# A change to a kernel

A Trainium2 kernel in Tile. Each change is traced through the code before it is run; then its result is given, and at the end why.

## The inputs

From the reference program:

~~~python
D_MODEL = 1024
BATCH = 1
SEQ = 512
DEPTH = 1
D_MIX = D_MODEL
ATTN_WIDTH = D_MIX // 2
HEAD_DIM = 64
N_HEADS = ATTN_WIDTH // HEAD_DIM
CONV_WIDTH = D_MIX - ATTN_WIDTH
CONV_GROUPS = CONV_WIDTH // HEAD_DIM
CONV_K = 31
D_IN = 3 * ATTN_WIDTH + N_HEADS + 2 * CONV_WIDTH
D_FF = int(math.ceil((8 * D_MODEL / 3) / 256) * 256)
Q_BLOCK = 128
N_MOD = 6
EPS = 1e-6
DEPTH_2 = 2
N_A_LAYERS = DEPTH_2 // 2
N_B_LAYERS = DEPTH_2 - N_A_LAYERS
M_EXPAND = 2
M_D_INNER = M_EXPAND * D_MODEL
M_HEADDIM = 64
M_HEADS = M_D_INNER // M_HEADDIM
M_GROUPS = 4
M_D_STATE = 128
M_D_CONV = 4
M_CHUNK = 128
M_CONV_DIM = M_D_INNER + 2 * M_GROUPS * M_D_STATE
M_IN_DIM = 2 * M_D_INNER + 2 * M_GROUPS * M_D_STATE + M_HEADS
SB_HEAD_DIM = 64
SB_HEADS = D_MODEL // SB_HEAD_DIM
SB_WIDTH = SB_HEADS * SB_HEAD_DIM
SB_BLOCK = 128
_drawn_inputs = setup_inputs
def setup_inputs(seed=0):
    out = dict(first_inputs(seed))
    for name, value in second_inputs(seed + 1).items():
        if name != "x":
            out[name + "_2"] = value
    return out
def setup_inputs(seed=0):
    import zlib
    import numpy as np
    out = dict(_drawn_inputs(seed))
    spreads = {}
    factors = {'conv_b': 8.0,
     'conv_ln_g': 3.706,
     'conv_ln_b': 8.0,
     'mix_pre_g': 2.847,
     'mix_post_g': 3.576,
     'ffn_pre_g': 2.721,
     'ffn_post_g': 4.053,
     'ada_b': 3.491,
     'ada_b_2': 4.789,
     'norm_g_2': 2.669,
     'm_conv_b_2': 8.0,
     'm_d_2': 11.914,
     'm_norm_g_2': 4.145,
     'kv_ada_b_2': 8.0,
     'kv_norm_g_2': 8.0}
    for name, (base, spread) in spreads.items():
        noise = np.random.default_rng([zlib.crc32(name.encode()), seed]).standard_normal(out[name].shape)
        drawn = base * np.exp(spread * noise) if base else spread * noise
        out[name] = __import__('jax').numpy.asarray(drawn.astype(out[name].dtype))
    for name, factor in factors.items():
        out[name] = (out[name] * factor).astype(out[name].dtype)
    return out
~~~

## The kernel

This version passes the check below. Parts that the changes do not touch are left out, as marked.

~~~python
from contextlib import ExitStack
from itertools import zip_longest
import concourse.bass as bass
import concourse.tile as tile
from concourse import mybir
from concourse._compat import with_exitstack
F32 = mybir.dt.float32
F32R = mybir.dt.float32r
I32 = mybir.dt.int32
BF16 = mybir.dt.bfloat16
AF = mybir.ActivationFunctionType
ALU = mybir.AluOpType
AX = mybir.AxisListType
P = 128
S = 512
D = 1024
NT = S // P
KD = D // P
EPS = 1e-6
# ... lines 20 to 25 stand in the diff
    def __init__(self, w, k0, nk, c0, nc, big=False):
        self.src = w[k0 * P : (k0 + nk) * P, c0 : c0 + nc].rearrange("(k p) c -> p k c", p=P)
        self.nk, self.nc, self.big = nk, nc, big
        self.parts = None
class Sums:
    def __init__(self, w, k, c0, f):
        self.src = w[k * P : (k + 1) * P, c0 : c0 + D].rearrange("(k p) c -> p k c", p=P)
        self.nk, self.nc, self.f = 1, D, f
class Raw:
    def __init__(self, w, k0, nk, c0, nc):
        self.src = w[k0 * P : (k0 + nk) * P, c0 : c0 + nc].rearrange("(k p) c -> p k c", p=P)
        self.nk, self.nc = nk, nc
class Out:
    def __init__(self, b, w, ktiles, acts, big=()):
        self.b, self.acts, self.ktiles = b, acts, ktiles
        self.units = [b.add(Unit(w, k, 1, 0, D, big=i in big)) for i, k in enumerate(ktiles)]
# ... lines 42 to 44 left out
    def split(self, p):
        nc = self.b.nc
        sp = self.sp[p] = self.b.big(F32R)
        for i in (0, 1):
            a = self.acts(self.ktiles[2 * p + i])
            nc.scalar.copy(sp[:, i, :], a)
            nc.vector.tensor_tensor(sp[:, 2 + i, :], a, sp[:, i, :].bitcast(F32), ALU.subtract)
    def steps(self, ts, ks, ahead=()):
        ahead = list(ahead)
        def step(t, hf, i):
            b = self.b
            if t not in self.pss:
                self.pss[t] = [b.psum("pa" if t < 2 else "ps") for _ in range(2)]
            if i // 2 not in self.sp:
                self.split(i // 2)
            wh, wl = b.take(self.units[i])
            if ahead and ahead[0] not in self.sp:
                self.split(ahead.pop(0))
            sp, j = self.sp[i // 2], i % 2
            tb, cs = slice(t * P, (t + 1) * P), slice(hf * 512, hf * 512 + 512)
            b.mm3(self.pss[t][hf], sp[:, j, tb], sp[:, 2 + j, tb], wh[:, 0, cs], wl[:, 0, cs], i == 0, i == self.n - 1)
            if t == NT - 1 and hf == 1:
                b.drop(self.units[i])
        return [lambda t=t, hf=hf, i=i: step(t, hf, i) for t in ts for hf in (0, 1) for i in ks]
    def rest(self, i0):
        steps = []
        for i in range(i0, self.n - 2, 2):
            steps += self.steps(range(NT), (i, i + 1), (i // 2 + 1,))
        return steps
class Body:
    def __init__(self, ctx, tc, A, out):
# ... lines 76 to 78 left out
        self.rawp = pool("rawp", NRAW)
        self.whip = pool("whip", NRING)
        self.wlop = pool("wlop", NRING)
        self.bp = pool("bp", 2)
# ... lines 83 to 85 left out
        self.junkp = pool("junkp", 1)
        self.ps = pool("ps", 4, space=bass.MemoryType.PSUM)
        self.uid = 0
        self.lo_n = 0
        self.lo_pool = (1, 2)
# ... lines 91 to 96 stand in the diff
            e = str(i.engine)
            if e in prev:
                self.tc.add_manual_dep(i, prev[e].name, mybir.DependencyInfo(
                    mybir.DependencyClass.NoSync, mybir.DependencyReason.DATA), reason="order")
            prev[e] = i
    def run(self, *lists):
        order = [((i + 0.5) / len(l), n, f) for n, l in enumerate(lists) for i, f in enumerate(l)]
        for _, _, f in sorted(order, key=lambda o: o[:2]):
            f()
            self.pump()
# ... lines 107 to 109 left out
    def psum(self, tag="ps"):
        return self.ps.tile([P, 512], F32, tag=tag, name=self.nm(tag))
    def w512(self, dt=F32):
        return self.wk.tile([P, 512], dt, tag="w512", name=self.nm("w"))
    def big(self, dt=F32):
        return self.lp.tile([P, 4, 512], dt, tag="big", name=self.nm("b"))
# ... lines 116 to 118 left out
    def add(self, u):
        self.plan.append(u)
        if isinstance(u, Unit):
            n = self.rate
            self.plan += self.sums[:n]
            self.sums = self.sums[n:]
        return u
    def load(self, upto=None):
        while self.nload < (len(self.plan) if upto is None else upto) and self.nraw < NRAW:
            u = self.plan[self.nload]
            t = self.rawp.tile([P, 1024], F32, tag="raw", name=self.nm("raw"))
            u.raw = t[:, : u.nk * u.nc]
            self.nc.sync.dma_start(u.raw.rearrange("p (k c) -> p k c", k=u.nk), u.src)
            self.nload += 1
            self.nraw += 1
    def split(self, u):
        nc = self.nc
        n = u.nk * u.nc
        if u.big:
            b = self.big(F32R).rearrange("p a b -> p (a b)")
# ... lines 139 to 143 left out
        nc.scalar.copy(hi[:, :n], u.raw)
# ... lines 145 to 148 left out
        r = lambda t: t[:, :n].rearrange("p (k c) -> p k c", k=u.nk)
        u.parts = r(hi), r(lo)
    def advance(self):
        if self.nsplit == len(self.plan):
            return False
        u = self.plan[self.nsplit]
        if isinstance(u, Raw) or (isinstance(u, Unit) and not u.big and self.ring == NRING):
            return False
        self.load()
        self.nsplit += 1
        self.nraw -= 1
        if isinstance(u, Sums):
            u.f(u.raw)
        else:
# ... lines 163 to 170 stand in the diff
        self.load()
        return u.parts
    def take_raw(self, u):
        assert self.plan[self.nsplit] is u, "the plan's order"
        self.load()
        self.nsplit += 1
        return u.raw.rearrange("p (k c) -> p k c", k=u.nk)
    def drop_raw(self):
        self.nraw -= 1
    def drop(self, *us):
        self.ring -= sum(not u.big for u in us)
    def mm3(self, ps, lh, ll, rh, rl, first, last):
        mm = self.nc.tensor.matmul
        mm(ps, lhsT=lh, rhs=rh, start=first, stop=False)
        mm(ps, lhsT=lh, rhs=rl, start=False, stop=False)
        mm(ps, lhsT=ll, rhs=rh, start=False, stop=last)
    def proj_f(self, w, c0, ncol, act, evac):
        steps = []
        for u0 in range(0, ncol, 256):
            un = min(256, ncol - u0)
            kk = 4 if un > 128 else KD
            units = [self.add(Unit(w, k0, kk, c0 + u0, un)) for k0 in range(0, KD, kk)]
            for j0 in range(0, un, P):
                box = []
                def step(k, j0=j0, m=min(P, un - j0), kk=kk, un=un, u0=u0, units=units, box=box):
                    if k == 0:
                        box.append(self.psum("pa"))
                    wh, wl = self.take(units[k // kk])
                    a = act()
                    self.mm3(box[0][:m, :], wh[:, k % kk, j0 : j0 + m], wl[:, k % kk, j0 : j0 + m],
                             a[0][k // 4][:, k % 4, :], a[1][k // 4][:, k % 4, :], k == 0, k == KD - 1)
                    if j0 + m == un and k % kk == kk - 1:
                        self.drop(units[k // kk])
                    if k == KD - 1:
                        evac((u0 + j0) // P, box[0])
                steps += [lambda k=k, f=step: f(k) for k in range(KD)]
        return steps
    def proj_t(self, w, c0, act, evac, first=False):
        units = [self.add(Unit(w, k0, 2, c0, 512, big=first and k0 < 4)) for k0 in range(0, KD, 2)]
        pss = {}
        def step(t, k):
            if k == 0:
                pss[t] = self.psum("pa")
            a = act()
            wh, wl = self.take(units[k // 2])
            tb = slice(t * P, (t + 1) * P)
            self.mm3(pss[t], a[0][k // 4][:, k % 4, tb], a[1][k // 4][:, k % 4, tb], wh[:, k % 2, :], wl[:, k % 2, :],
                     k == 0, k == KD - 1)
            if t == NT - 1 and k % 2 == 1:
                self.drop(units[k // 2])
            if k == KD - 1:
                evac(t, pss[t])
        if first:
            return [[lambda t=t, k=k: step(t, k) for k in range(KD)] for t in range(NT)]
        return [lambda t=t, k=k + i: step(t, k) for k in range(0, KD, 2) for t in range(NT) for i in (0, 1)]
    def consts(self):
# ... lines 227 to 234 left out
        self.ones = t([P, P], F32, "ones")
# ... lines 236 to 254 left out
        nc.gpsimd.affine_select(out=self.U, in_=self.ones, pattern=[[1, P]], base=0, channel_multiplier=-1,
# ... lines 256 to 264 left out
    def rows_to_cols(self, rows, name):
# ... lines 266 to 273 left out
        def f():
            ps = self.psum()
# ... lines 276 to 278 left out
    def bcast_row(self, row):
        t = self.bp.tile([P, D], F32, tag="bc", name=self.nm("bc"))
        self.nc.sync.dma_start(t, row.partition_broadcast(P))
        return t
    def ada_sums(self, w, c0, c, fin):
        nc = self.nc
        box = {}
        def step(k):
            def f(raw):
                if k == 0:
                    box["a"] = self.bp.tile([P, D], F32, tag="bc", name=self.nm("acc"))
                acc, ck = box["a"], c[:, k : k + 1]
                if k == 0:
                    nc.vector.tensor_scalar(acc, raw, ck, None, ALU.mult)
# ... lines 293 to 299 stand in the diff
        nc = self.nc
        def fin(acc):
            ps = self.psum()
            for j in range(KD):
                nc.tensor.matmul(ps[:, j : j + 1], lhsT=acc[:, j * P : (j + 1) * P], rhs=self.ones[:, 0:1],
                                 start=True, stop=True)
            g = self.cp.tile([P, KD], F32, name=name, tag=name)
            b = self.v[bias]
            if gain is None:
                nc.vector.tensor_tensor(g, ps[:, :KD], b, ALU.add)
            else:
                nc.vector.scalar_tensor_tensor(g, ps[:, :KD], 1.0, b, ALU.add, ALU.add)
                nc.vector.tensor_tensor(g, g, self.v[gain], ALU.mult)
            self.mods[name] = g
        return self.ada_sums(w, c0, c, fin)
    def ada_row(self, w, c0, brow, grow, c, name):
# ... lines 316 to 338 stand in the diff
        box = {}
        def step(hf, k0, u):
            hs = slice(hf * 512, hf * 512 + 512)
            def f():
                if hf == 0 and k0 == 0:
                    box["G"] = self.bcast_row(grow)
                if k0 == 0:
                    box["ps"] = self.psum("pa")
                    box["b"] = self.w512()
                    nc.sync.dma_start(box["b"][0:1, :], brow[:, hs])
                raw = self.take_raw(u)
                ps = box["ps"]
                for k in (0, 1):
                    nc.tensor.matmul(ps, lhsT=c[:, k0 + k : k0 + k + 1].to_broadcast([P, P]), rhs=raw[:, k, :],
                                     start=k0 + k == 0, stop=False)
                self.drop_raw()
                if k0 == KD - 2:
                    nc.tensor.matmul(ps, lhsT=self.ones[0:1, :], rhs=box["b"][0:1, :], start=False, stop=True)
                    g = box["G"][:, hs]
                    nc.vector.tensor_tensor(g, ps, g, ALU.mult)
                    self.mods[name] = box["G"]
            return f
        return [[step(hf, k0, self.add(Raw(w, k0, 2, c0 + hf * 512, 512))) for k0 in range(0, KD, 2)]
                for hf in (0, 1)]
# ... lines 363 to 365 left out
    def rstd2(self, a, b, y):
        nc = self.nc
        e, m, q, r, u = (self.small() for _ in range(5))
        return [
            lambda: nc.vector.tensor_scalar(e, a, EPS, None, ALU.add),
            lambda: nc.scalar.activation(q, b, AF.Sqrt, bias=e),
            lambda: nc.vector.tensor_scalar(m, b, e, 0.5, ALU.add, ALU.mult),
# ... lines 373 to 376 left out
    def rsqrt(self, m, new):
# ... lines 378 to 380 left out
        nc.vector.tensor_scalar(y.bitcast(I32), i.bitcast(I32), -1, 0x5F3759DF, ALU.mult, ALU.add)
# ... lines 382 to 389 left out
    def block(self, t, pss, gate, norm, mod=None, h=None, keep=None):
# ... lines 391 to 393 left out
        hs = [slice(0, 512), slice(512, 1024)]
# ... lines 395 to 430 left out
        def f():
            G, Sh = (self.mods[n] for n in mod)
# ... lines 433 to 449 left out
    def boundary(self, out, gate, norm, mod, h, first, keep=None):
# ... lines 451 to 468 left out
    def log1p_exp(self, x, n):
# ... lines 470 to 479 left out
        for d in (15.0, 13.0, 11.0, 9.0, 7.0, 5.0, 3.0):
            nc.vector.scalar_tensor_tensor(p, p, 1.0 / d, q, ALU.add, ALU.mult)
        nc.vector.scalar_tensor_tensor(p, p, 1.0, s, ALU.add, ALU.mult)
        nc.vector.tensor_scalar(p, p, 2.0, None, ALU.mult)
        return p
    def stack(self, hi, lo, src, r, scale=None):
        nc = self.nc
        if scale is None:
            nc.scalar.copy(hi, src[r : r + 64, :])
# ... lines 489 to 492 left out
    def stack_q(self, qs, src, e):
        h, l = slice(64 * e, 64 * e + 64), slice(64 - 64 * e, 128 - 64 * e)
        self.stack(qs[h, :], qs[l, :], src, 64 * e, 0.125)
    def stack_k(self, ks, kx, src, e):
        nc = self.nc
        h, l = slice(64 * e, 64 * e + 64), slice(64 - 64 * e, 128 - 64 * e)
        self.stack(ks[h, :], ks[l, :], src, 64 * e)
        nc.scalar.copy(kx[l, :], src[64 * e : 64 * e + 64, :])
        nc.vector.tensor_copy(kx[h, :], ks[l, :].bitcast(F32))
    def qk(self, ps, qs, ks, kx, t, mask, extra=None):
        nc = self.nc
        N = (t + 1) * P
        tb = slice(t * P, N)
        nc.tensor.matmul(ps[:, :N], lhsT=qs[:, tb], rhs=ks[:, :N], start=True, stop=False)
        nc.tensor.matmul(ps[:, tb], lhsT=self.identb, rhs=mask, start=False, stop=False)
        if extra is not None:
            nc.tensor.matmul(ps[:, :N], lhsT=extra[0], rhs=extra[1][:, :N], start=False, stop=False)
        nc.tensor.matmul(ps[:, :N], lhsT=qs[:, tb], rhs=kx[:, :N], start=False, stop=True)
# ... lines 511 to 513 left out
    def pv(self, Ps, v, c0, done, scale=None, tag="pa"):
        nc = self.nc
        box, pts = {}, {}
        def mms(t, e):
            po = box["po"]
            for s in range(t + 1):
                c = c0 + 64 * e
                nc.tensor.matmul(po[:, t * P + 64 * e : t * P + 64 * e + 64], lhsT=pts[t, e][:, s * P : (s + 1) * P],
                                 rhs=v[:, s, c : c + 64], start=s == 0, stop=s == t)
        def trans(t, e):
            if t == 0 and e == 0:
                box["po"] = self.psum(tag)
            N = (t + 1) * P
            ps = self.psum()
            p = Ps()[e][t]
            for s in range(t + 1):
                nc.tensor.transpose(ps[:, s * P : (s + 1) * P], p[:, s * P : (s + 1) * P], self.ident)
            pts[t, e] = self.w512()
            nc.scalar.copy(pts[t, e][:, :N], ps[:, :N])
        def out():
            o = box["o"] = self.w512()
            po = box["po"]
            if scale is None:
                nc.scalar.copy(o, po)
            else:
                nc.vector.tensor_tensor(o.rearrange("p (a d) -> p a d", d=64), po.rearrange("p (a d) -> p a d", d=64),
                                        scale().unsqueeze(2).to_broadcast([P, 8, 64]), ALU.mult)
        def back():
            o = box["o"]
            ps = self.psum()
            for t in range(NT):
                nc.tensor.transpose(ps[:, t * P : (t + 1) * P], o[:, t * P : (t + 1) * P], self.ident)
# ... lines 546 to 557 stand in the diff
        nc, A = self.nc, self.A
        w = A["w_in"][0]
        act = lambda: self.h
        h = self.h = self.new_h()
        got = {}
        keep = lambda n: lambda j, ps: got.__setitem__(n, ps)
        cu = []
        for k in range(KD):
            u = Unit(w, k, 1, 0, D)
            u.src = w[k * P : (k + 1) * P, 1544:2568].rearrange("(k p) (b c) -> p (k b) c", p=P, b=2)[:, :, 0:384]
            u.nk, u.nc = 2, 384
            cu.append(self.add(u))
        self.sums = (self.ada_cols(A["ada_w"][0], 4 * D, self.c1, "bG2", "gG2", "G2")
                     + self.ada_cols(A["ada_w"][0], 3 * D, self.c1, "bS2", None, "S2"))
        c3 = [self.proj_f(w, c0 + 3 * P, P, act, keep(n)) for n, c0 in (("val", 1544), ("gate", 2056))]
        v = []
        self.rate = 2
        pv = self.proj_t(w, 1024, act, lambda t, ps: nc.scalar.copy(v[0][:, t, :], ps))
        self.rate = 1
        pf = self.proj_f(w, 1536, 8, act, keep("f"))
        X, Y, Q = [], [], []
        for i in range(4):
            def eq(j, ps):
                X.append(self.big(F32R))
                if not Y:
                    Y.append(self.big(F32R))
                for e in (0, 1):
                    self.stack_q(X[-1][:, e, :], ps, e)
            def ek(j, ps, i=i):
                for e in (0, 1):
                    self.stack_k(X[-1][:, 2 + e, :], Y[0][:, 2 * (i % 2) + e, :], ps, e)
            Q.append((self.proj_f(w, i * P, P, act, eq), self.proj_f(w, 512 + i * P, P, act, ek)))
        g1 = self.ada_pe(A["ada_w"][0], 2 * D, A["ada_b"][:, 2 * D : 3 * D], A["mix_post_g"], self.c1, "g1")
        y, at = [], []
        out = Out(self, A["w_o"][0], [4, 5, 6, 7, 0, 1, 2, 3],
                  lambda k: at[0][:, k, :] if k < 4 else y[0][:, k - 4, :])
        assert not self.sums
        yield
        taps, ptaps = [], []
        y.append(self.big())
        us = self.big()
        yc = y[0]
        def conv(ct, val, gate):
            sg = self.w512()
            nc.scalar.activation(sg, gate, AF.Sigmoid)
            u = us[:, ct, :]
            nc.vector.tensor_tensor(u, val, sg, ALU.mult)
            def tap(d):
                wc = self.conv_w[:, (30 - d) * 4 + ct : (30 - d) * 4 + ct + 1]
                acc = yc[:, ct, d:]
                def f():
                    if d == 0:
                        nc.scalar.activation(acc, u, AF.Identity, scale=wc, bias=self.v_conv_b[:, ct : ct + 1])
                    elif ct < 3:
                        nc.vector.scalar_tensor_tensor(acc, u[:, : S - d], wc, acc, ALU.mult, ALU.add)
                    else:
                        p = self.w512()[:, : S - d]
                        nc.scalar.mul(p, u[:, : S - d], wc)
                        nc.gpsimd.tensor_tensor(acc, acc, p, ALU.add)
                return f
            tap(0)()
            return [tap(d) for d in range(1, 31)]
        def some(l, n):
            r, l[:n] = l[:n], []
            return r
        self.startup()
        acc = [self.psum("pa" if j < 4 else "ps") for j in range(6)]
        self.lo_pool = (1, 1)
        self.first_h(0)
        for k in range(KD):
# ... lines 628 to 630 left out
            for ct in range(3):
                if ct == 1 and side:
                    self.first_cols(k + 1, side)
                for b in range(2):
                    cs = slice(ct * P, ct * P + P)
                    self.mm3(acc[2 * ct + b], wh[:, b, cs], wl[:, b, cs], h[0][k // 4][:, k % 4, :],
                             h[1][k // 4][:, k % 4, :], k == 0, k == KD - 1)
            if k + 2 < KD:
                self.pump()
            if k == 4:
                self.later()
        self.rest()
        tp = [conv(ct, acc[2 * ct], acc[2 * ct + 1]) for ct in range(3)]
        taps += [t for z in zip(*tp) for t in z]
        self.run(c3[0] + c3[1], some(taps, 12))
        ptaps += conv(3, got["val"], got["gate"])
        self.lo_pool = (1, 2)
        v.append(self.big())
        self.run(pv, some(taps, 18), some(ptaps, 8))
        self.run(pf)
        f = self.w512()
        nc.scalar.activation(f[:8, :], got["f"][:8, :], AF.Identity, bias=self.b_f)
        hl = self.w512(F32R)
        nc.gpsimd.memset(hl.bitcast(F32), 0.0)
        lf = self.small_f = self.w512()[:, :32]
        def f1():
            ps = self.psum()
# ... lines 658 to 661 left out
        def f2():
            ps = self.psum()
            for c in range(NT):
                for b in range(c + 1):
                    nc.tensor.matmul(ps[:8, c * P : (c + 1) * P], lhsT=lf[:, 8 * b : 8 * b + 8],
                                     rhs=self.U if b == c else self.ones, start=b == 0, stop=b == c)
            nc.scalar.mul(hl[0:8, :], ps[:8, :], -1.0)
            nc.vector.scalar_tensor_tensor(hl[32:40, :], ps[:8, :], -1.0, hl[0:8, :].bitcast(F32),
                                           ALU.mult, ALU.subtract)
        self.run(Q[0][0][:4])
        f1()
        self.run(Q[0][0][4:] + Q[0][1][:4], some(taps, 5))
        f2()
        self.run(Q[0][1][4:], some(taps, 3), some(ptaps, 2))
        at.append(self.big())
        pr = {}
        def scores(i):
            pr[i] = Ps, rs, ri = self.probs(), self.small(8), self.small(8)
            def step(t, e):
                N = (t + 1) * P
                hh = 2 * i + e
                ps = self.psum()
                self.qk(ps, X[i][:, e, :], X[i][:, 2 + e, :], Y[0][:, 2 * (i % 2) + e, :], t, self.mask_le,
                        (self.E[:, hh : hh + 1].to_broadcast([P, P]), hl))
                nm = self.small()
                nc.vector.reduce_max(nm, ps[:, :N], AX.X, negate=True)
                nc.scalar.activation(Ps[e][t], ps[:, :N], AF.Exp, bias=nm,
                                     accum_out=rs[:, 2 * t + e : 2 * t + e + 1])
                if t == NT - 1 and e == 1:
                    nc.vector.reciprocal(ri, rs)
            return [lambda t=t, e=e: step(t, e) for t in range(NT) for e in (0, 1)]
        def attend(i, tag="pa"):
            return self.pv(lambda: pr[i][0], v[0], i * P,
                           lambda ps: nc.scalar.copy(at[0][:, i, :], ps), lambda: pr[i][2], tag)
        main = [q for i in range(1, 4) for q in Q[i]] + g1
        for i in range(4):
            self.run(main[2 * i], attend(i - 1) if i else [], some(taps, 8), some(ptaps, 3))
            self.run(main[2 * i + 1], scores(i), some(taps, 5), some(ptaps, 3))
        for t in taps + ptaps:
            t()
        box = {}
        def mean():
            mu = self.psum()
            for ct in range(4):
                nc.tensor.matmul(mu, lhsT=self.ones, rhs=yc[:, ct, :], start=ct == 0, stop=ct == 3)
            for ct in range(4):
                nc.vector.scalar_tensor_tensor(yc[:, ct, :], mu, -1.0 / 512.0, yc[:, ct, :], ALU.mult, ALU.add)
        def square(ct):
            sq = self.w512()
            nc.scalar.activation(sq, yc[:, ct, :], AF.Square)
            if ct == 0:
                box["var"] = self.psum()
            nc.tensor.matmul(box["var"], lhsT=self.ones, rhs=sq, start=ct == 0, stop=ct == 3)
        def factor():
            m = self.w512()
            nc.vector.tensor_scalar(m, box["var"], 1.0 / 512.0, EPS, ALU.mult, ALU.add)
            box["r"] = self.rsqrt(m, self.w512)
        def scale(ct):
            nc.vector.tensor_tensor(yc[:, ct, :], yc[:, ct, :], box["r"], ALU.mult)
            nc.scalar.activation(yc[:, ct, :], yc[:, ct, :], AF.Silu, scale=self.v_ln_g[:, ct : ct + 1],
                                 bias=self.v_ln_b[:, ct : ct + 1])
        ln = [mean] + [lambda ct=ct: square(ct) for ct in range(4)] + [factor]
        ln += [lambda ct=ct: scale(ct) for ct in range(4)]
        self.run(attend(3, "ps"), ln)
        self.run(out.steps((0, 1), range(4), (0, 1)))
        self.run(out.steps((2, 3), range(4), (2,)))
        self.run(out.rest(4))
        self.h = self.new_h()
        self.lo_pool = (1, 2)
        self.boundary(out, lambda: self.mods["g1"], True, ("G2", "S2"), act, self.first["ffn"])
    def ffn(self):
        nc, A = self.nc, self.A
# ... lines 734 to 741 left out
        def eut(t, ps):
            nc.vector.tensor_tensor(gt[t], ps, gt[t], ALU.mult)
            pt = self.psum()
            for j in range(4):
                nc.tensor.transpose(pt[:, j * P : (j + 1) * P], gt[t][:, j * P : (j + 1) * P], self.ident)
            nc.scalar.copy(g[0][:, :, t * P : (t + 1) * P], pt.rearrange("p (j c) -> p j c", j=4))
        self.first["ffn"] = self.proj_t(w, 0, act, egt, first=True)
        self.sums = (self.ada_row(A["ada_w"][0], 5 * D, A["ada_b"][:, 5 * D : 6 * D], A["ffn_post_g"], self.c1, "g2")
                     + self.ada_cols(a2[0], D, self.c2, "bGm", "gGm", "Gm")
                     + self.ada_cols(a2[0], 0, self.c2, "bSm", None, "Sm")
                     + self.ada_cols(kw, D, self.c2, "bGk", "gGk", "Gk")
                     + self.ada_cols(kw, 0, self.c2, "bSk", None, "Sk"))
        ut = self.proj_t(w, F, act, eut)
        main = []
        for u0 in range(512, F, 256):
# ... lines 757 to 760 left out
            def eu(j, ps, gs=gs, u0=u0):
                i = u0 // P + j
                if i // 4 == len(g):
                    g.append(self.big())
                nc.vector.tensor_tensor(g[i // 4][:, i % 4, :], ps, gs[j], ALU.mult)
            main += self.proj_f(w, u0, 256, act, eg) + self.proj_f(w, F + u0, 256, act, eu)
        out = Out(self, A["w_ffn_out"][0], list(range(F // P)), lambda k: g[k // 4][:, k % 4, :])
        assert not self.sums
        yield
        g.append(self.big())
        self.run(ut)
        self.run(main)
        self.run(out.rest(0))
        self.h = self.new_h()
        self.boundary(out, lambda: self.mods["g2"], True, ("Gm", "Sm"), act, self.first["mamba"])
    def mamba(self):
# ... lines 777 to 781 left out
        got, z, xsT, BC, yT = {}, {}, {}, [], []
# ... lines 783 to 789 left out
        def conv(idx, dst):
            def f(j, ps):
                i = idx + j
                cv = self.w512()
                nc.scalar.activation(cv, ps, AF.Identity, scale=mw()[:, 72 + i : 73 + i], bias=mb()[:, i : i + 1])
                for d in (1, 2, 3):
                    m = (3 - d) * 24 + i
                    nc.vector.scalar_tensor_tensor(cv[:, d:], ps[:, : S - d], mw()[:, m : m + 1], cv[:, d:],
                                                   ALU.mult, ALU.add)
                nc.scalar.activation(dst(j), cv, AF.Silu)
            return f
# ... lines 801 to 816 left out
        main = [pxbc(0)]
# ... lines 818 to 868 left out
        def ssd(g):
            box = {}
            B, C = lambda: BC[0][:, 2 * (g % 2), :], lambda: BC[0][:, 2 * (g % 2) + 1, :]
            hs = slice(8 * g, 8 * g + 8)
            q = lambda n, c: hb(QT[:, n, 32 * c + 8 * g : 32 * c + 8 * g + 8])
            cs_ = [slice(c * P, (c + 1) * P) for c in range(NT)]
            def scores():
                ps = self.psum()
                for cs in cs_:
                    nc.tensor.matmul(ps[:, cs], lhsT=B()[:, cs], rhs=C()[:, cs], start=True, stop=True)
                box["sc"] = self.w512()
                nc.scalar.copy(box["sc"], ps)
# ... lines 881 to 936 left out
            def gate(c):
# ... lines 938 to 950 left out
            def trans(c):
# ... lines 952 to 955 left out
                nc.scalar.copy(yT[g][:, :, cs_[c]], ps.rearrange("p (j c) -> p j c", j=4))
            L = lambda f, *a: lambda: f(*a)
            s = [scores, bt, L(xs, 0), L(state, 0)]
# ... lines 959 to 967 left out
            e = [L(gate, c) for c in range(NT)] + [factor, L(norm, 0)]
# ... lines 969 to 971 left out
        for g in range(3):
            s, e = ssd(g)
            self.run(main[g + 1], s + e)
        s, e = ssd(3)
        self.run(main[4], s)
        self.run(out.steps((0, 1), range(4), (0, 1)), e)
        self.run(out.steps((2, 3), range(4), (2,)))
        self.run(out.rest(4))
        self.h = self.new_h()
        self.xnT = [self.big(), self.big()]
        self.boundary(out, lambda: self.mods["gm"], False, ("Gk", "Sk"), act, self.first["sb"], lambda: self.xnT)
    def sb(self):
# ... lines 984 to 986 left out
        vs, ks, ots, X, Y, zt = [], [], [], [], [], {}
        def ev(hf):
            def f(t, ps):
                if t == 0:
                    vs.append(self.big())
                nc.scalar.copy(vs[hf][:, t, :], ps)
            return f
        def ek(j, ps):
            if j % 4 == 0:
                ks.append(self.big())
            nc.scalar.copy(ks[j // 4][:, j % 4, :], ps)
        self.first["sb"] = self.proj_t(kw, 1024, act, ev(0), first=True)
        self.sums = self.ada_row(A["ada_w_2"][1], 2 * D, A["ada_b_2"][1:2, 2 * D :], None, self.c2, "gs")
        pv1 = self.proj_t(kw, 1024 + 512, act, ev(1))
        pk = self.proj_f(kw, 0, D, act, ek)
        Q = []
        for i in range(8):
            def eq(j, ps, i=i):
                X.append(self.big(F32R))
                if not Y:
                    Y.append(self.big(F32R))
                for e in (0, 1):
                    self.stack_q(X[i][:, e, :], ps, e)
            def ez(j, ps, i=i):
                for e in (0, 1):
                    self.stack_k(X[i][:, 2 + e, :], Y[0][:, 2 * (i % 2) + e, :], ks[i // 4][:, i % 4, :], e)
                zt[i] = self.w512()
                nc.scalar.activation(zt[i], ps, AF.Sigmoid)
                nc.vector.tensor_tensor(zt[i], ps, zt[i], ALU.mult)
            Q.append((self.proj_f(qw, i * P, P, act, eq), self.proj_f(qw, D + i * P, P, act, ez)))
        out = Out(self, A["sb_out_w_2"][0], list(range(8)), lambda k: ots[k // 4][:, k % 4, :], big=(4, 5, 6, 7))
        assert not self.sums
        yield
        self.run(pv1)
        h4 = [[None, None], [None, None]]
        def mod(k):
            if k % 4 == 0:
                for i in (0, 1):
                    h4[i][k // 4] = self.big(F32R)
            g, s = self.mods["Gs"][:, k : k + 1], self.mods["Ss"][:, k : k + 1]
            y = self.w512()
            nc.scalar.activation(y, self.xnT[k // 4][:, k % 4, :], AF.Identity, scale=g, bias=s)
# ... lines 1029 to 1035 left out
        def scores(i):
            Ps = pr[i] = self.probs()
            def step(t, e):
                N = (t + 1) * P
                ps = self.psum()
                self.qk(ps, X[i][:, e, :], X[i][:, 2 + e, :], Y[0][:, 2 * (i % 2) + e, :], t, self.mask_lt)
                pr_, R = Ps[e][t], self.w512()
                nc.scalar.activation(R[:, :N], ps[:, :N], AF.Sigmoid, scale=-1.0)
                nc.scalar.activation(pr_, ps[:, :N], AF.Sigmoid)
                nc.vector.tensor_tensor_scan(R[:, 0:N][:, ::-1], R[:, 0:N][:, ::-1], R[:, 0:N][:, ::-1], 1.0,
                                             ALU.mult, ALU.bypass)
                nc.gpsimd.tensor_tensor(pr_[:, : N - 1], pr_[:, : N - 1], R[:, 1:N], ALU.mult)
            return [lambda t=t, e=e: step(t, e) for t in range(NT) for e in (0, 1)]
        def attend(i, tag="pa"):
            def done(ps):
                if i % 4 == 0:
                    ots.append(self.big())
                nc.vector.tensor_tensor(ots[i // 4][:, i % 4, :], ps, zt[i], ALU.mult)
            return self.pv(lambda: pr[i], vs[i // 4], i % 4 * P, done, None, tag)
        self.run(Q[0][0] + Q[0][1])
        for i in range(7):
            self.run(Q[i + 1][0], attend(i - 1) if i else [])
            self.run(Q[i + 1][1], scores(i))
        self.run(out.steps((0, 1), (0, 1)), attend(6))
        self.run(out.steps((0, 1), (2, 3)), scores(7))
        self.run(out.steps((0, 1), (4, 5)), attend(7, "ps"))
        gate = self.mods["gs"]
        fg = self.bcast_row(A["final_g_2"].unsqueeze(0))
        nc.scalar.activation(self.small(), self.ones[:, 0:1], AF.Sqrt, scale=0.0)
        def end(t):
            st = self.block(t, lambda: out.pss[t], lambda: gate, False)
# ... lines 1067 to 1071 left out
            for i in range(2):
                cs = slice(i * 512, i * 512 + 512)
# ... lines 1074 to 1076 left out
        self.run(out.steps((0,), (6, 7)))
        end(0)
        self.run(out.steps((1,), (6, 7)))
        end(1)
        self.run(out.steps((2,), range(8)))
        end(2)
        self.run(out.steps((3,), range(8)))
        end(3)
    def startup(self):
# ... lines 1086 to 1091 left out
        nc.scalar.dma_start(st[8:24, 0:P], rows(ab[:, 0 : 2 * D]))
# ... lines 1093 to 1096 left out
        def ada_raw(k):
            v = self.big().rearrange("p a (k c) -> p (a k) c", c=256)
            for b in (0, 1):
                nc.sync.dma_start(v[:, :, b * P : (b + 1) * P],
                                  aw[:, b * D + k * P : b * D + k * P + P].rearrange("(k p) c -> p k c", p=P))
# ... lines 1102 to 1107 left out
        ps = self.psum()
# ... lines 1109 to 1128 left out
        ps = self.psum()
# ... lines 1130 to 1132 left out
        nc.tensor.matmul(ps, lhsT=self.ones, rhs=dg, start=True, stop=True)
        nc.scalar.copy(R, ps)
        def first_sums(k):
# ... lines 1136 to 1138 left out
            acc = self.w512()[:, :256]
# ... lines 1140 to 1170 left out
        steps = []
# ... lines 1172 to 1231 left out
~~~

## The check

Each version is built for the chip and then run in the instruction-level simulator with its race detector on. The run must end, and the outputs must be finite and agree with the reference within bounds. A version can fail by a data race, a semaphore race, a deadlock, NaN or inf, wrong values, a read of memory that it has not written, or a refusal by the build. The simulator fills memory that was never written with NaN and refuses most reads of bytes that still belong to an earlier tile. Tile gives a tile its slot at its first write; tiles of one tag take their slots in the order in which the code first writes them, while other ready work may be reordered; a deadlock over slots is found when the kernel is built.

## Change 1, to the kernel above

~~~diff
--- before.py
+++ after.py
@@ -20,6 +20,7 @@
 NEG = -1.0e30
 NRAW = 3
 NRING = 4
+LAG = 3
 BOUNDARY = ("m0 a0 b0 c0 m1 a1 m2 n0 e0 c1 a2 r0 f0 m3 n1 e1 c2 a3 p0x r1 f1 p0y n2 e2 c3 r2 f2 p1 "
             "n3 e3 r3 f3 p2 p3")
 class Unit:
@@ -91,6 +92,7 @@
         self.plan, self.sums, self.rate = [], [], 1
         self.nload = self.nsplit = self.nraw = self.ring = 0
         self.mods = {}
+        self.delayed = []
     def pin(self):
         prev = {}
         for i in list(self.nc.cur_bb.bb.instructions):
@@ -163,8 +165,15 @@
             self.split(u)
         return True
     def pump(self):
+        for d in list(self.delayed):
+            d[0] -= 1
+            if d[0] == 0:
+                self.delayed.remove(d)
+                d[1]()
         if self.advance():
             self.load()
+    def after(self, n, f):
+        self.delayed.append([n, f])
     def take(self, u):
         while u.parts is None:
             assert self.advance(), "the plan's order"
@@ -293,7 +302,7 @@
                 else:
                     nc.vector.scalar_tensor_tensor(acc, raw, ck, acc, ALU.mult, ALU.add)
                 if k == KD - 1:
-                    fin(acc)
+                    self.after(10, lambda: fin(acc))
             return f
         return [Sums(w, k, c0, step(k)) for k in range(KD)]
     def ada_cols(self, w, c0, c, bias, gain, name):
@@ -316,23 +325,28 @@
         nc = self.nc
         def fin(acc):
             b = [self.w512() for _ in range(2)]
-            for hf in range(2):
-                hs = slice(hf * 512, hf * 512 + 512)
-                nc.sync.dma_start(b[hf][0:1, :], brow[:, hs])
-                nc.vector.tensor_tensor(acc[0:1, hs], acc[0:1, hs], b[hf][0:1, :], ALU.add)
             if grow is not None:
                 G = self.bcast_row(grow)
             else:
                 G = self.bp.tile([P, D], F32, tag="bc", name=self.nm("pl"))
             for hf in range(2):
-                g = G[:, hf * 512 : hf * 512 + 512]
-                ps = self.psum()
-                nc.tensor.matmul(ps, lhsT=self.ones, rhs=acc[:, hf * 512 : hf * 512 + 512], start=True, stop=True)
-                if grow is not None:
-                    nc.vector.tensor_tensor(g, ps, g, ALU.mult)
-                else:
-                    nc.scalar.copy(g, ps)
-            self.mods[name] = G
+                nc.sync.dma_start(b[hf][0:1, :], brow[:, hf * 512 : hf * 512 + 512])
+            def bias():
+                for hf in range(2):
+                    hs = slice(hf * 512, hf * 512 + 512)
+                    nc.vector.tensor_tensor(acc[0:1, hs], acc[0:1, hs], b[hf][0:1, :], ALU.add)
+            def row():
+                for hf in range(2):
+                    g = G[:, hf * 512 : hf * 512 + 512]
+                    ps = self.psum()
+                    nc.tensor.matmul(ps, lhsT=self.ones, rhs=acc[:, hf * 512 : hf * 512 + 512], start=True, stop=True)
+                    if grow is not None:
+                        nc.vector.tensor_tensor(g, ps, g, ALU.mult)
+                    else:
+                        nc.scalar.copy(g, ps)
+                self.mods[name] = G
+            self.after(8, bias)
+            self.after(16, row)
         return self.ada_sums(w, c0, c, fin)
     def ada_pe(self, w, c0, brow, grow, c, name):
         nc = self.nc
@@ -546,12 +560,12 @@
             done(ps)
         order = [(t, e) for t in range(NT) for e in (0, 1)]
         steps = []
-        for i in range(10):
+        for i in range(8 + LAG):
             def f(i=i):
                 if i < 8:
                     trans(*order[i])
-                if i >= 2:
-                    mms(*order[i - 2])
+                if i >= LAG:
+                    mms(*order[i - LAG])
             steps.append(f)
         return steps + [out, back]
     def fox(self):
~~~

### Trace

1. Hunks in order.
 - `LAG = 3`: a new constant.
 - `self.delayed = []`: a Python list of countdowns.
 - `pump`/`after`: each pump decrements the countdowns, runs those that reach 0, then advances the plan.
 - `ada_sums`: `fin(acc)` moves to 10 pumps after the last sum. Touches `acc` (pool `bp`, tag "bc", 2 slots, [128,1024] F32).
 - `ada_row`: `G` is now fetched first, then the two bias rows `b` (tag "w512"). `bias` comes 8 pumps later and `row` 16 pumps later. Touches tags "bc", "w512" and "ps".
 - `pv`: the lag between `trans` and `mms` grows from 2 to 3, and the step list from 10 to 11. Touches "w512" tiles `pts` and PSUM `po`.

2. Pump bookkeeping. `for d in list(self.delayed)` walks a copy, so an entry added inside `fin` is not decremented in the same pump. An entry registered by `advance` in pump p runs in pump p+10. The two nested entries run at p+18 and p+26. The default closure question: does `lambda: fin(acc)` see the right tile? `acc` is a local of that call of `f`, and `fin` is the one of that chain. The closure is sound.

3. `pv`, by hand. With LAG 3, `range(11)`: i=0..7 call `trans(order[i])`; i=3..10 call `mms(order[0..7])`. All eight pairs are accumulated before `out`. At i=3, `trans` writes the fourth `pts` while the first is still unread, so four w512 tiles are live instead of three. The size of pool `wk` is in a line left out, so this cannot be settled. The accumulation groups in `po` keep their order, each running start to stop within one `mms` call on one 64-column range. The values are unchanged.

4. `ada_cols` under the delay. The question is whether a third "bc" tile is needed before `fin` runs. In `fox` the chains are G2 and S2: two accumulators, two slots. The next "bc" tile in the printed order is `bcast_row(grow)` of `ada_pe` for g1, reached only after all Q projections in `main`, many tens of steps after S2's last sum. Nothing printed in `fox` closes a cycle.

5. `ada_row` for "g2" in `ffn`. `self.sums` is g2 (8 sums), then Gm, Sm, Gk, Sk, each of 8. `add` inserts `self.sums[:n]` after each `Unit`, and `fox` left `self.rate = 1`. `ut` adds 4 units (`range(0, KD, 2)`) with s1..s4. `main` for the first 256 columns adds 2 units for the gate half and 2 for the up half, with s5..s8. The next unit U9 is followed by s9, the first sum of Gm.

6. Pump distance from s8 to s9. A unit is refused at `self.ring == NRING`, which is 4. U8 can be split when U4 is dropped, on the last of `ut`'s 32 steps. The pump after that advances s8; call it p, at about main step 1. U9 needs U5 dropped, at `j0 + m == un and k % kk == kk - 1`, which is j0=128, k=3, step 12 of `main`. That pump splits U9, and the following one runs s9. So s9 falls at about p+12. The estimate assumes the ring was kept full; if not, the split runs earlier or through `take`, and a shift of a few pumps does not carry it past p+26.

7. The "bc" tiles in those pumps:
 - before p: `acc_g2` is first written at s1 and holds one slot.
 - p+10: `fin` runs. `G = self.bcast_row(grow)` issues a DMA that first writes G. It takes the second slot (the g1 row was last used by `fox`'s boundary).
 - p+12: s9 runs `nc.vector.tensor_scalar(acc, raw, ck, None, ALU.mult)`, the first write of `acc_Gm`. It is a third tile for two slots.
 - p+18: `bias` writes `acc_g2[0:1]` on VectorE.
 - p+26: `row` reads `acc_g2` in the matmuls and reads and writes G.
 G stays live until `boundary` at the end of `ffn` through `self.mods["g2"]`. Hence the slot for `acc_Gm` can only come from `acc_g2`, whose last readers are the matmuls of `row`.

8. Is that a wait that can still be met? `acc_Gm`'s first write needs the matmuls of `row`. Those need the `bias` adds, since both touch `acc_g2` row 0. The `bias` adds are VectorE instructions written after s9. If VectorE's order were free, they could go ahead. But `pin` walks the instructions and adds `self.tc.add_manual_dep(i, prev[e].name, ...)` for each engine, reason "order". So each VectorE instruction stands behind the one before it in the text. The call to `pin` is in a line left out, but the method has no other use. The cycle is: s9 waits for the release of `acc_g2`; the release waits for `row`'s matmuls; they wait for `bias`; `bias` is behind s9 on VectorE.

9. A possible second arm of the same cycle. Between p+12 and p+26 there are about 14 projection steps, whose evacuations include `nc.vector.tensor_tensor(g[i // 4]..., ps, gs[j], ALU.mult)` in `eu`, behind s9 on VectorE. TensorE's own stream before `row` may need those PSUM tiles back. This adds to the cycle and is not required for it.

10. If s9 came before p+10 instead, would it be better? Then `acc_g2` and `acc_Gm` hold both slots, and G's DMA waits for `acc_g2`. The bias-row DMAs come after it on the same `nc.sync` queue: `nc.sync.dma_start(b[hf][0:1, :], ...)` follows `bcast_row`. `bias` needs them and `row` needs `bias`, so that is again a cycle. The removed code read the bias and used `acc` with G inside one `fin`, before the next chain could claim a slot. Either phase therefore fails.

11. The other chains in `ffn`. Gm, Sm, Gk and Sk would share one slot beside G. The gap between one chain's s8 and the next chain's first sum is again 12 against a delay of 10, so `fin`'s matmuls would be written before the next first write. That closes. In `sb`, the "gs" row is the only chain of its list, and `fg` comes far later, so two slots suffice there.

12. Operand legality. `bias` uses VectorE on SBUF rows starting at partition 0 for both inputs. `row` keeps its operands, with PSUM read once per VectorE instruction, inside the Trainium skill's PSUM rule of at most one tensor input from PSUM. Nothing is refused here.

13. Ranking. The fault met first is the third "bc" tile in the g2 row of `ffn`, with only two slots and a release that lies behind the waiting instruction in the pinned VectorE order. A slot cycle holds for either phase of the plan. The w512 pressure from LAG and from `b` is only possible. The forecast is that the build finds a cycle over slots.

Verdict before the run: it deadlocks (chance of passing: 7 in 100).

### Result

The version deadlocked.

~~~text
DeadlockException: Deadlock detected!
Tile acc_664_3124 (needed by I-3125, InstTensorScalarPtr from kernel.py::301) is waiting for a slot of tag 'bc' of pool 'bp' (bufs=2); all of that tag's slots are held by acc_552_2601, bc_660_3108.
Tile raw_665_3126 (needed by I-3127, InstDMACopy from kernel.py::133) is waiting for a slot of tag 'raw' of pool 'rawp' (bufs=3); all of that tag's slots are held by raw_653_3064, raw_655_3071, raw_663_3119.
If the tiles on a line above must be live at the same time, raise bufs= for their tag or give some of them another tag.
  line 1242, in kernel: with tile.TileContext(nc) as tc:
~~~

## Trying a fix

Step 7, with the pinned order of step 8, found this fault. `acc_664_3124`, `acc_Gm` there, cannot take a 'bc' slot for I-3125: `acc_552_2601` awaits `row`, and `bc_660_3108` is G. The 'raw' line only follows, as I-3125 must read its raw tile. Pending work has to be written before a chain opens.

~~~diff
--- before.py
+++ after.py
@@ -175,4 +175,7 @@
     def after(self, n, f):
         self.delayed.append([n, f])
+    def flush(self):
+        while self.delayed:
+            self.delayed.pop(0)[1]()
     def take(self, u):
         while u.parts is None:
@@ -296,4 +299,5 @@
             def f(raw):
                 if k == 0:
+                    self.flush()
                     box["a"] = self.bp.tile([P, D], F32, tag="bc", name=self.nm("acc"))
                 acc, ck = box["a"], c[:, k : k + 1]
~~~

At s9 the flush writes `bias` and `row` before `acc_Gm` is first written, so `acc_g2` is released by instructions ahead of s9, in either phase of the plan. Bias precedes row, and no pool grows. The remaining risk is later code: delayed PSUM use while `Out` holds four "ps" tiles, or w512 pressure from `LAG` in `sb`, whose pool size is not printed. Most chains end well before their `Out`, so a pass is likelier. Chance of passing: 77 in 100.

The patched version passed the check.

The run confirms that no slot cycle is left and that `LAG` at 3 builds; the patched version was not run on a chip. The patch cures the fault. It gives up part of the delay: where `flush` meets a pending `fin`, `bias` or `row`, it writes them at once, for the g2 row about 2 pumps after `fin` instead of 8 and 16. "Most chains end well before their `Out`" is, for `mamba`, a guess at left-out lines.

## Why change 1 failed

The rule that decides the case is that a third tile of a tag with two slots, both held, waits for a release, and that release must not lie behind the waiting instruction in a pinned engine order. The wait comes from the message, the order from the code. In the original kernel `fin` ran whole inside the last sum, so its matmuls preceded the next chain's first write.

On a chip. The build stops while the instructions are being ordered, so no program exists and nothing reaches a chip.

The trace in hindsight. The verdict before the run was right. Steps 7 and 8 decided it and hold. The recount agrees: U8 splits after `ut`'s last step, s8 comes one pump later, and s9 after the 13th `main` step, 12 pumps on.

The message has `bc_660` before `acc_664`, which settles step 6's phase; step 10's other phase was not run. Step 8 rests on a left-out call of `pin`. Step 3 left the size of `wk` open; the patched version keeps `LAG = 3` and passed, so the "w512" slots suffice there.

To carry over. When one callback is split into delayed pieces, count the slots that its tiles hold from first write to last read, and check whether the next tile of that tag can be first written before the delayed piece that frees one.
